# A change to a kernel

A Trainium2 kernel in Tile. Each change is traced through the code before it is run; then its result is given, and at the end why.

## The inputs

From the reference program:

~~~python
D_MODEL = 2048
BATCH = 1
SEQ = 512
DEPTH = 1
CTX_LEN = 256
GRID_W = 64
HEAD_DIM = 128
ATT_W = (3 * D_MODEL) // 4
N_Q_HEADS = ATT_W // HEAD_DIM
N_KV_HEADS = 4
Q_PER_KV = N_Q_HEADS // N_KV_HEADS
KV_W = N_KV_HEADS * HEAD_DIM
FNET_W = D_MODEL // 4
N_FNET_GROUPS = 4
FNET_GROUP = FNET_W // N_FNET_GROUPS
ROPE_THETA = 10000.0
ROPE_AXIS_DIM = HEAD_DIM // 2
ROPE_NFREQ = ROPE_AXIS_DIM // 2
Q_BLOCK = 128
EPS = 1e-6
OFF_Q = 0
OFF_K = OFF_Q + ATT_W
OFF_V = OFF_K + KV_W
OFF_ZA = OFF_V + KV_W
OFF_UB = OFF_ZA + ATT_W
OFF_ZB = OFF_UB + FNET_W
OFF_GA = OFF_ZB + FNET_W
OFF_GB = OFF_GA + D_MODEL
IN_W = OFF_GB + D_MODEL
R_ZA = 0
R_UB = OFF_UB - OFF_ZA
R_ZB = OFF_ZB - OFF_ZA
R_GA = OFF_GA - OFF_ZA
R_GB = OFF_GB - OFF_ZA
kernel_name = "hybrid_gqa_fnet_gated_dit_block"
_drawn_inputs = setup_inputs
def setup_inputs(seed: int = 0) -> dict:
    key = jax.random.key(seed)
    ks = jax.random.split(key, 16)
    f32 = jnp.float32
    nrm = lambda k, shape, s: jax.random.normal(k, shape, f32) * s
    return {
        "x": nrm(ks[0], (BATCH, SEQ, D_MODEL), 1.0),
        "c": nrm(ks[1], (BATCH, D_MODEL), 1.0),
        "ctx": nrm(ks[2], (BATCH, CTX_LEN, D_MODEL), 1.0),
        "c_ctx": nrm(ks[3], (D_MODEL,), 1.0),
        "w_ada": nrm(ks[4], (DEPTH, D_MODEL, 3 * D_MODEL), D_MODEL ** -0.5),
        "b_ada": nrm(ks[5], (DEPTH, 3 * D_MODEL), 0.01),
        "norm_g": 1.0 + nrm(ks[6], (DEPTH, D_MODEL), 0.01),
        "w_in": nrm(ks[7], (DEPTH, D_MODEL, IN_W), D_MODEL ** -0.5),
        "q_norm_g": 1.0 + nrm(ks[8], (DEPTH, HEAD_DIM), 0.01),
        "k_norm_g": 1.0 + nrm(ks[9], (DEPTH, HEAD_DIM), 0.01),
        "w_proj_a": nrm(ks[10], (DEPTH, ATT_W, D_MODEL), ATT_W ** -0.5),
        "w_proj_b": nrm(ks[11], (DEPTH, FNET_W, D_MODEL), FNET_W ** -0.5),
        "w_out": nrm(ks[12], (DEPTH, D_MODEL, D_MODEL), D_MODEL ** -0.5),
        "final_g": 1.0 + nrm(ks[13], (D_MODEL,), 0.01),
    }
def setup_inputs(seed=0):
    import zlib
    import numpy as np
    out = dict(_drawn_inputs(seed))
    spreads = {}
    factors = {'ctx': 5.043,
     'b_ada': 8.0,
     'norm_g': 8.0,
     'q_norm_g': 8.0,
     'k_norm_g': 8.0,
     'final_g': 5.567}
    for name, (base, spread) in spreads.items():
        noise = np.random.default_rng([zlib.crc32(name.encode()), seed]).standard_normal(out[name].shape)
        drawn = base * np.exp(spread * noise) if base else spread * noise
        out[name] = __import__('jax').numpy.asarray(drawn.astype(out[name].dtype))
    for name, factor in factors.items():
        out[name] = (out[name] * factor).astype(out[name].dtype)
    return out
~~~

## The kernel

This version passes the check below. Parts that the changes do not touch are left out, as marked.

~~~python
from contextlib import ExitStack
import numpy as np
import concourse.bass as bass
import concourse.tile as tile
from concourse import mybir
from concourse._compat import with_exitstack
from concourse.masks import make_identity
F32 = mybir.dt.float32
F32R = mybir.dt.float32r
ACT = mybir.ActivationFunctionType
ALU = mybir.AluOpType
AX = mybir.AxisListType
PSUM = bass.MemoryType.PSUM
DRAM = bass.MemoryType.DRAM
P = 128
D = 2048
T = 512
C = 256
KK = D // P
HD = 128
NH = 12
NKV = 4
GQ = NH // NKV
NKEY = T + C
KT = NKEY // P
EPS = 1e-6
GRID = 64
THETA = 10000.0
O_Q, O_K, O_V, O_ZA, O_UB, O_ZB, O_GA, O_GB, IN_W = 0, 1536, 2048, 2560, 4096, 4608, 5120, 7168, 9216
START = [O_UB + P * i for i in range(4)] + [O_ZB + P * i for i in range(4)]
NS = len(START)
# ... lines 32 to 38 stand in the diff
CHAIN = ((0, 0), (0, 1), (1, 1), (1, 0))
PRODUCTS = (("P1", "A11", 0, "a"), ("Q5", "Z5", 1, "b"), ("P2", "A12", ((1, 0),), "a"), ("Q6", "S2", 2, "b"),
            ("P7", "S3", ((0, 0),), "c"), ("Q3", "S4", ((1, 1),), "b"), ("Q4", "A22", 3, "c"))
ONE_GROUP = ("P1", "Q5", "P2", "Q6", "P7", "Q3", "Q4")
OUT_GROUP = ("P1", "P2", "Q5", "Q6", "P7", "Q3", "Q4")
BY_DVE_GATES, BY_DVE_OUT = (1,), ()
KINDS = ("qz", "qz", "qz", "gate", "gate", "kv", "gate", "gate")
NQZ, KV = 3, 5
LAST = len(KINDS) - 1
CTX_FORMS = ("A11", "Z5", "A12", "A22", "S3", "S2", "S4")
def context_piece(g, name, pc):
    n = 28 * (g - NQZ) + 4 * ONE_GROUP.index(name) + pc
    if n % 2 == 0 and 0 <= n < 8:
        return "cn", n // 2
    if n % 6 == 0 and 18 <= n < 42:
        return "cr", n // 6 - 3
CHUNKS = (0, 2, 1, 3)
BRANCH_A, BRANCH_B = (0, 1, 2, 3, 4, 5), (6, 7)
def between(g, name, pc):
    f, ready = {"P1": ("Z5", True), "Q5": ("S3", True), "P2": ("S2", pc > 1), "Q6": ("S4", False),
                "P7": ("S4", True)}.get(name, (None, True))
    return [(f, pc % 2, ready)] if f and g == 0 and (pc > 1 or name == "P2") else []
XCH = [(0, 2), (2, 2), (4, 4), (8, 4), (12, 2), (14, 2)]
def start_pieces():
    off, r = 0, []
    for p in STEPS:
        cols = p[1] * p[3] * P
        r.append((off, cols) + p)
        off += cols * P
    return r
@with_exitstack
def block_kernel(ctx, tc, xT, ctx_rows, ctx_toks, x, c_row, w_ss, w_gate, vecs, qkg, rope, dft_c, dft_s,
                 w_start, w_g, w_pab, w_o, final_g, out):
    nc = tc.nc
    sb = lambda name, bufs=1, side="left": ctx.enter_context(tc.tile_pool(name=name, bufs=bufs, side=side))
    def region(name, side="left", **kw):
        st = ExitStack()
        return st, st.enter_context(tc.tile_pool(name=name, bufs=1, side=side, **kw))
    const = sb("const")
    hm = sb("hm", KK)
    wp = sb("wp")
    fm = ctx.enter_context(tc.tile_pool(name="fm", bufs=1, reuse_waits="tile"))
    whole = {}
    for n, f in enumerate(("S3", "Z5")):
        for h in range(2):
            whole[f, h] = fm.tile([P, 4, 256], F32, tag=f"s{2 * n + h}", bufs=1, name=f"{f}{h}")
    dsc = ctx.enter_context(tc.tile_pool(name="dsc", bufs=1, space=DRAM))
    gs = dsc.tile([KK, P], F32, name="gs")
# ... lines 87 to 92 left out
    pss, ps = region("ps", None, space=PSUM)
    cnt = [0]
    def uid(s):
        cnt[0] += 1
        return f"{s}{cnt[0]}"
    turns = {}
    def slot(pool, shape, dt=F32):
        n = turns[pool] = turns.get(pool, -1) + 1
        return pool.tile([P] + list(shape), dt, tag=f"s{n % KK}", bufs=1, name=uid("s"))
    def hm_tile(shape, dt, name):
        return slot(hm, shape[1:], dt)
    def bank(shape=(P, 512)):
        return ps.tile(list(shape), F32, tag="b1", bufs=4, name=uid("pb"))
    def bank2():
        return ps.tile([P, 512], F32, tag="b2", bufs=2, name=uid("pd"))
    def bank3():
        return ps.tile([P, 512], F32, tag="b3", bufs=2, name=uid("pc"))
# ... lines 110 to 114 left out
    raw_pools, hl_pools = [(wp, RAW, "raw", RAW)], [wp] * HL
# ... lines 116 to 122 left out
    def start_load():
        e = todo[0]
        if callable(e):
            if e():
                todo.pop(0)
                return True
            return False
        used = [p for a in ahead for p, _ in a.raws]
        free = [p for p in raw_pools for _ in range(p[1] - used.count(p))]
        if len(e.parts) > len(free) or e.stage == 0 and (not chain or left[e.pc]):
            return False
        todo.pop(0)
        for p, src in zip(free, e.parts):
            raw = p[0].tile([P, 1024], F32, tag=p[2], bufs=p[3], name=uid("wr"))[:, : e.cols]
            asks[0].dma_start(raw if len(src.shape) == 2 else raw.rearrange("p (i j c) -> p i j c", i=4, j=2), src)
            e.raws.append((p, raw))
# ... lines 139 to 143 left out
    may, asks = [0], [nc.sync]
    def load_more():
        while todo and len(ahead) < 8 and may[0] and start_load():
            may[0] -= 1
# ... lines 148 to 154 left out
    def hl_tiles():
        hl_pools.append(hl_pools.pop(0))
# ... lines 157 to 161 left out
        return [pool.tile([P, 1024], F32R, tag=t, bufs=hl_pools.count(pool), name=uid("w" + t)) for t in ("hi", "lo")]
    last_split = [None]
    look = [1]
    def split_piece(e):
        if e.out is not None or e.kind == "raw":
            return
        raws = [r for _, r in e.raws]
        src = raws.pop(0) if e.stage is None else chain[e.pc]
# ... lines 170 to 180 left out
        if e.nxt is not None:
# ... lines 182 to 186 left out
    def get(key):
# ... lines 188 to 195 left out
        free.extend(p[0::2] for p, _ in e.raws if p in retired)
        return e.raws[0][1] if e.kind == "raw" else e.out
    def get_aside(key):
        while not any(e.key == key for e in ahead):
            assert start_load(), key
        e = next(e for e in ahead if e.key == key)
# ... lines 202 to 204 left out
    def slot_tile(p, shape, dt):
        return p[0].tile([P] + list(shape), dt, tag=p[1], bufs=1, name=uid("s"))
    def take(shape, dt=F32, pool=None):
        p = next((p for p in free if p[0] is pool), free[0])
# ... lines 209 to 212 left out
    def give(*ts):
        free.extend(home.pop(id(t))[0] for t in ts)
# ... lines 215 to 226 left out
    small = const.tile([P, 6 * KK], F32, name="small")
    nc.sync.dma_start(small, vecs)
    cvt, bada, ng = small[:, : 2 * KK], small[:, 2 * KK : 5 * KK], small[:, 5 * KK :]
    bsc1 = const.tile([P, KK], F32, name="bsc1")
    nc.vector.tensor_scalar(bsc1, bada[:, KK : 2 * KK], 1.0, None, op0=ALU.add)
    shift = const.tile([P, KK, 2], F32, name="shift")
    gain = const.tile([P, KK, 2], F32, name="gain")
    gcol = const.tile([P, KK], F32, name="gcol")
    gparts = const.tile([P, 2 * KK], F32, name="gparts")
    pairs = []
    hhi = [None] * KK
    hlo = [None] * KK
    for p in start_pieces():
        if p[2:5:2] == (KK - 4, 4):
            for q in range(2):
                stream(("dfts", q), dft_s[:, q], 1024, 2, "raw")
            stream(("dftc", 0), dft_c, 256, 1, "raw")
        stream(("start", p), w_start[p[0] : p[0] + P * p[1]].rearrange("(p c) -> p c", p=P), p[1], p[2 + 1])
    kept = {}
    def tiles(key):
        new = [take((1024,), F32R) for _ in range(2)]
        kept.setdefault(key, []).extend(new)
        return new
    def stream_product(name, g, w, by_dve):
        what = next(p[2] for p in PRODUCTS if p[0] == name)
# ... lines 252 to 261 left out
    flat = lambda v: v.rearrange("p t c -> p (t c)")
    def stream_keys(g):
        stream(("K", g), flat(k_d[g]), NKEY, KT, "raw")
        stream(("V", g), flat(v_d[g]), NKEY, KT, dst=lambda: tiles(g))
# ... lines 266 to 270 left out
    for g in range(LAST + 1):
        for name in ONE_GROUP:
            if (g, name) == (LAST, "Q4"):
                stream_keys(0)
            if g == KV:
                f = CTX_FORMS.index(next(f for n, f, _, _ in PRODUCTS if n == name))
                stream(("cf", name), cf_d[:, :, f].rearrange("i p j c -> p i j c"), 1024, 8, dst=ctx_tiles)
            stream_product(name, g, w_g[g], BY_DVE_GATES)
            for pc in range(4):
                p = context_piece(g, name, pc)
                if p:
                    src, cols = (ctx_toks[p[1]], 1024) if p[0] == "cn" else (ctx_rows[p[1]], 4 * C)
                    stream(p, src, cols, 1, "raw")
                    todo.insert(len(todo) - 4 + pc, todo.pop())
    for i in range(2):
        stream(("b", i), flat(b_d[i]), 1024, 2, dst=lambda: tiles("b"))
# ... lines 287 to 295 left out
    for name in OUT_GROUP:
        stream_product(name, 8, w_o[1], BY_DVE_OUT)
        if name in DONE:
            half, c = DONE[name]
            stream(("x", half, 2 + c), flat(x[half, 2 + c]), 1024, 1, "raw")
    for name in ONE_GROUP:
        stream_product(name, 9, w_o[0], BY_DVE_OUT)
        half, c = {"P2": (0, 0), "P7": (1, 1), "Q3": (1, 0)}.get(name, (0, 0))
        if name == "Q3":
            stream(("x", 0, 1), flat(x[0, 1]), 1024, 1, "raw")
            todo.insert(len(todo) - 5, todo.pop())
        if name in ("P2", "P7", "Q3"):
            stream(("x", half, c), flat(x[half, c]), 1024, 1, "raw")
    pst, ppool = region("part", "right")
    part = ppool.tile([P, NS, T], F32, name="part")
    pt = lambda i: part[:, i, :]
    pa, pap = region("pa", "right")
    xt = pap.tile([P, KK, T], F32, name="xt")
    def wada_load(kb, h):
        w = pap.tile([P, 8, 256], F32, tag="wada", bufs=4, name=uid("wa"))
        (nc.gpsimd if kb > 2 else nc.sync).dma_start(w, w_ss[kb, :, 8 * h : 8 * h + 8, :])
        return w
    for a, n in XCH:
        nc.sync.dma_start(xt[:, a : a + n, :], xT[:, a : a + n, :])
    c2 = pap.tile([P, KK, 32], F32, name="c2")
    nc.vector.memset(c2, 0.0)
    rt = pap.tile([P, 1], F32, name="rt")
    ce = pap.tile([P, 2 * KK], F32, name="ce")
# ... lines 324 to 327 left out
    nc.vector.tensor_tensor(c2[:, :, 0:2].rearrange("p k j -> p j k"),
                            cvt.rearrange("p (j k) -> p j k", j=2),
                            ce.rearrange("p (j k) -> p j k", j=2), op=ALU.mult)
    def token_norms():
        t = hm_tile([P, 2, T], F32, name=uid("nm"))
# ... lines 333 to 336 left out
        acc = bank2()
        for q in range(0, KK, 2):
            two = hm_tile([P, 2, T], F32, name=uid("sq"))
            a, b = two[:, 0, :], two[:, 1, :]
            nc.scalar.activation(a, xt[:, q, :], ACT.Square)
            if q in (4, 8, 10):
                nc.vector.tensor_tensor(b, xt[:, q + 1, :], xt[:, q + 1, :], op=ALU.mult)
            else:
                nc.scalar.activation(b, xt[:, q + 1, :], ACT.Square)
            nc.vector.tensor_tensor(a, a, b, op=ALU.add)
            nc.tensor.matmul(acc, ones, a, start=q == 0, stop=q == KK - 2)
        for t in range(4):
            k = slice(32 * t, 32 * t + 32)
            nc.scalar.activation(r[k], acc[k, t * P : t * P + P], ACT.Sqrt, bias=eps_t[k, 0:1], scale=1.0 / D)
        nc.vector.reciprocal(r, r)
        return pick, r
    def spread(pick, r):
        acc = bank3()
        for t in range(4):
            nc.tensor.matmul(acc[:, t * P : t * P + P], pick[:, t, :], r, start=True, stop=True)
        return acc
    wada = {(0, h): wada_load(0, h) for h in range(2)}
    may[0] = 3
    load_more()
    wada.update({(1, h): wada_load(1, h) for h in range(2)})
    may[0] = 1
    load_more()
    asks[0] = nc.scalar
    def make_h(hi, lo, src, rr, kb, j):
        tmp = src
        first = nc.vector.scalar_tensor_tensor(tmp, src, gain[:, kb, j : j + 1], rr, op0=ALU.mult, op1=ALU.mult)
        act = nc.scalar.activation(hi, tmp, ACT.Identity, bias=shift[:, kb, j : j + 1])
        second = nc.vector.scalar_tensor_tensor(lo, tmp, shift[:, kb, j : j + 1], hi.bitcast(F32),
                                                op0=ALU.add, op1=ALU.subtract)
        return first, second, act
    def matvec(acc, pieces):
        kk = 0
# ... lines 374 to 382 stand in the diff
        sp = acc[:, 256:]
        for i in range(2):
            turned = nc.tensor.transpose(sp[:, P * i : P * i + P], o[:, P * i : P * i + P], ident)
        if kb == 0:
            with tc.issue_after(turned.ins):
                rx0.append(spread(*norms))
            warm(3, o)
        r = pap.tile([P, 2, 2], F32, tag="ada_r", bufs=2, name=uid("adr"))
        nc.vector.tensor_reduce(r, sp.rearrange("p (h g r) -> p h r g", h=2, g=4)[:, :, 0:2, :], axis=AX.X, op=ALU.add)
        return r
    def warm(n, src):
        for _ in range(n):
            nc.tensor.matmul(wacc[:, :256], ones, src, start=True, stop=True)
    def start_work():
        def keep(dst, acc, first):
            if first:
                nc.scalar.copy(dst, acc)
            else:
                nc.vector.tensor_tensor(dst, acc, dst, op=ALU.add)
        sums_u = [bank() for _ in range(4)]
        for p in start_pieces():
            kb, nk, t, nt = p[2:]
            if (kb, t) == (KK - 4, 4):
                yield 0
            wh, wl = get(("start", p))
            for i in range(nt):
                whole_sum = t + i < 4
                acc = sums_u[t + i] if whole_sum else bank3()
                c = slice(P * i, P * i + P)
                for k in range(nk):
                    mm3(acc, wh[:, k, c], wl[:, k, c], hhi[kb + k], hlo[kb + k],
                        k == 0 and not (whole_sum and kb), k == nk - 1, cont=whole_sum and kb > 0)
                if not whole_sum or kb + nk == KK:
                    keep(pt(t + i), acc, kb == 0 or whole_sum)
# ... lines 417 to 427 stand in the diff
    norms = token_norms()
    modulation(0)
    def form_row(j):
        a, b = xt[:, j, :], xt[:, j + 8, :]
        h, i = divmod(j, 4)
        d = pap.tile([P, 1], F32, tag="d", bufs=2, name=uid("d"))
        nc.vector.tensor_tensor(d, shift[:, j, 0:1], shift[:, j + 8, 0:1], op=ALU.subtract)
        nc.vector.tensor_tensor(whole["S3", h][:, i, :], a[:, :256], a[:, 256:], op=ALU.subtract)
        nc.vector.scalar_tensor_tensor(whole["Z5", h][:, i, :], a[:, 256:], d, b[:, 256:], op0=ALU.add, op1=ALU.subtract)
    work = start_work()
# ... lines 438 to 444 stand in the diff
        ins = make_h(hhi[kb], hlo[kb], xt[:, kb, :], rx if kb else rx0[0], kb, 0)
        if kb >= 8:
            form_row(kb - 8)
        if kb == 0:
            nc.scalar.copy(rx, rx0[0])
            split_piece(ahead[0])
            with tc.issue_after(ins[1].ins):
                for e in ahead[1:3]:
                    split_piece(e)
        owed = 0
        for k, nk, t, nt in STEPS:
            if k + nk > kb:
                break
# ... lines 458 to 471 stand in the diff
    pa.close()
    rp = ctx.enter_context(tc.tile_pool(name="rp", bufs=1, reuse_waits="tile"))
    chain += [rp.tile([P, 1024], F32, name=f"R{pc}") for pc in range(4)]
    raw_pools += [(rp, 1, f"raw{i}", 1) for i in range(2)]
    fn, fnp = region("fn")
    uh = fnp.tile([P, 4, T], F32R, name="uh")
    ul = fnp.tile([P, 4, T], F32R, name="ul")
    fch = fnp.tile([P, 2, 256], F32R, name="fch")
    fsq = fnp.tile([P, 2, 2, 2, T], F32R, name="fsq")
    def halves(g):
        u2 = fnp.tile([P, T], F32, tag="u2", bufs=2, name=uid("u2"))
        nc.vector.tensor_tensor(u2[:, :256], part[:, g, :256], part[:, g, 256:], op=ALU.add)
        nc.vector.tensor_tensor(u2[:, 256:], part[:, g, :256], part[:, g, 256:], op=ALU.subtract)
        split_from(u2, uh[:, g, :], ul[:, g, :])
    for q in range(2):
        split_from(get(("dfts", q)).rearrange("p (m n) -> p m n", m=2), fsq[:, 0, q], fsq[:, 1, q])
    raw = get(("dftc", 0))
    split_from(raw, fch[:, 0, :], fch[:, 1, :])
    for g in range(4):
        halves(g)
    for _ in work:
        pass
    AH = {}
    def channels(g):
        ah = fnp.tile([P, 4, 256], F32R, tag="ah", bufs=2, name=uid("ah"))
        al = fnp.tile([P, 4, 256], F32R, tag="al", bufs=2, name=uid("al"))
        for m2 in range(2):
            acc = bank()
            for i in range(2):
                mt = 2 * m2 + i
                s = slice(mt * P, (mt + 1) * P)
                mm3(acc[:, 256 * i : 256 * i + 256], uh[:, g, s], ul[:, g, s], fch[:, 0, :], fch[:, 1, :], True, True)
            split_from(acc.rearrange("p (i n) -> p i n", i=2), ah[:, 2 * m2 : 2 * m2 + 2, :], al[:, 2 * m2 : 2 * m2 + 2, :])
        AH[g] = ah, al
    def positions(g):
        ah, al = AH.pop(g)
        acc = bank()
        for e in range(2):
            o = acc[:, 256 * e : 256 * e + 256]
            n = slice(256 * e, 256 * e + 256)
            for a in range(2):
                c = slice(128 * a, 128 * a + 128)
                for r in range(2):
                    mm3(o, ah[:, 2 * e + r, c], al[:, 2 * e + r, c], fsq[:, 0, a, r, n], fsq[:, 1, a, r, n],
                        a == 0 and r == 0, a == 1 and r == 1)
        alt = lambda v: v.rearrange("p (s e) -> p e s", e=2)
        nc.vector.scalar_tensor_tensor(alt(part[:, 4 + g, :]), acc.rearrange("p (e s) -> p e s", e=2), 1.0 / 256.0,
                                       alt(part[:, 4 + g, :]), op0=ALU.mult, op1=ALU.mult)
    def gate_b(g):
        z = part[:, 4 + g, :]
        e = fnp.tile([P, T], F32, tag="sil", bufs=1, name=uid("e"))
        nc.scalar.activation(e, z, ACT.Sigmoid)
        nc.vector.tensor_tensor(z, z, e, op=ALU.mult)
    channels(0)
    channels(1)
    for g in range(4):
        gate_b(g)
        positions(g)
        if g < 2:
            channels(g + 2)
    fn.close()
    for i in range(2):
        nc.gpsimd.dma_start(b_d[i], part[:, 4 + 2 * i : 6 + 2 * i, :])
    pst.close()
    pss.close()
    fm2 = ctx.enter_context(tc.tile_pool(name="fm2", bufs=1, reuse_waits="tile"))
    fms = [fm] * 4 + [fm2] * (KK - 4)
    turn_fm = [4]
# ... lines 540 to 547 stand in the diff
        if (f, h) == ("S4", 1):
            whole[f, h] = new_ev().rearrange("p t (j c) -> p (t j) c", j=2)
        c = slice(256, 512) if f == "S2" else slice(0, 256)
        for i in range(2):
            rows = slice(2 * i, 2 * i + 2)
            a, b = (v[:, :, c].bitcast(F32) for v in pairs[4 + 2 * h + i])
            o, v = whole[f, h][:, rows, :], src[:, rows, :]
            nc.vector.tensor_tensor(o, a, v, op=ALU.add if f == "S2" else ALU.subtract)
            nc.vector.tensor_tensor(o, o, b, op=ALU.add)
    def split_form(src):
        pair_of = []
        for _ in range(2):
            i = turn_fm[0] % KK if turn_fm[0] < KK else (2, 3, 0, 1)[turn_fm[0] % 4]
            turn_fm[0] += 1
            pair_of.append(slot_tile((fms[i], f"s{i}"), (4, 256), F32R))
        hi, lo = pair_of
# ... lines 564 to 569 stand in the diff
        return psp.tile([P, 2, 512], F32, tag=tag, bufs=2, name=uid(tag))
    forms = {"A11": [(hhi[j][:, :256], hlo[j][:, :256]) for j in range(8)],
             "A12": [(hhi[j + 8][:, :256], hlo[j + 8][:, :256]) for j in range(8)],
             "A22": [(hhi[j + 8][:, 256:], hlo[j + 8][:, 256:]) for j in range(8)]}
    jobs = []
    def job():
        if jobs:
            jobs.pop(0)()
    class Banks:
        def __init__(self):
            self.b = [pair("x") for _ in range(2)]
        def __getitem__(self, i):
            return self.b[i[1]][i[0], 0, i[2]]
    class Group:
        def __init__(self, g, forms, new, done, tags, last=None):
            self.g, self.forms, self.new, self.done, self.tags, self.last = g, forms, new, done, tags, last
            self.acc, self.V, self.more = {}, None, None
        def mm(self, a, form, j, t, w, start, stop, cont=False):
            s = slice(t * P, (t + 1) * P)
            ah, al = self.forms[form][j]
            mm3(a[:, t, :], ah[:, s], al[:, s], w[0][:, j % 2, :], w[1][:, j % 2, :],
                start, stop, cont)
        def run(self, name):
            form, which = next((f, c) for n, f, _, c in PRODUCTS if n == name)
            start = which not in self.acc
            if start:
                self.acc[which] = Banks() if self.last and which == "c" else pair(self.tags[which])
            a = self.acc[which]
            if name == "Q4" and self.last:
                return self.finish(a, form)
            if self.more:
                self.more.begin(name)
            for pc in range(4):
                w = get((name, self.g, pc))
# ... lines 604 to 615 left out
                p = None if self.last else context_piece(self.g, name, pc)
# ... lines 617 to 625 left out
            elif name == "P2":
                self.done(0, 0, a, None)
# ... lines 628 to 631 left out
            elif name == "P7" and self.last:
                for t in range(2):
                    sub(self.V[:, t, :], self.V[:, t, :], a[:, t, :])
                self.done(1, 1, self.V, self.V)
            elif name == "P7":
                sub(self.V, self.V, a)
                self.done(1, 1, self.V, self.V)
            elif name == "Q3":
                if not self.last:
                    sub(self.X, a, self.X)
                self.done(0, 1, a if self.last else self.X, self.X)
            elif name == "Q4":
                sub(self.Y, a, self.Y)
                self.done(1, 0, self.Y, self.Y)
            if self.more:
                self.more.end(name, which)
        def finish(self, a, form):
            w = []
            for t in range(2):
# ... lines 651 to 656 left out
                self.last(self.Y, a, t)
    def gate_done(half, c, v, t):
        t = new_ev() if t is None else t
        g = KINDS[: group.g].count("gate")
# ... lines 661 to 698 left out
    def qz_done(half, c, v, t):
        if c:
            e = pair("x" if half else "y")
# ... lines 702 to 704 left out
        else:
            r = rotated(half, v, pair("y"))
# ... lines 707 to 710 left out
    def kv_done(half, c, v, t):
        r = v.rearrange("p t (g d) -> p t g d", g=4) if c else rotated(half, v, pair("y", 1) if half else pair("x"))
        for b in range(2):
            nc.scalar.dma_start(by_group((v_d if c else k_d)[:, :, 2 * half + b, :]), r[:, b])
    class Context:
        def __init__(self):
            self.acc, self.e = pair("y"), flat(new_ev())
            self.X, self.Y = self.e[:, :512], self.e[:, 512:]
            t = rp.tile([P, 1024], F32, tag="raw1", bufs=1, name="cxe")
# ... lines 720 to 724 left out
        def products(self, name, which, pc, w, start):
            a = self.acc[:, 1 if which == "b" else 0, :]
# ... lines 727 to 731 left out
        def end(self, name, which):
            a = self.acc[:, 1 if which == "b" else 0, :]
# ... lines 734 to 766 left out
    def context_squares(i, raw):
        nc.scalar.activation(raw, raw, ACT.Square, accum_out=sums[:, i : i + 1])
# ... lines 769 to 774 left out
    def context_spread():
        acc = pair("y")[:, 0, :C]
        for b in range(2):
            nc.tensor.matmul(acc[:, b * P : b * P + P], ones, diag[:, b, :], start=True, stop=True)
        nc.scalar.copy(crs, acc)
    def context_row(i, raw):
        t, raw = cparts, raw.rearrange("p (b s c) -> p b s c", b=4, s=2)
        a11, a21, a12, a22, s3, s2, s4 = (t[:, f] for f in range(7))
        for j in range(2):
            for q in range(2):
                kb = 2 * i + j + 8 * q
                nc.vector.scalar_tensor_tensor(t[:, 2 * q : 2 * q + 2, j, :], raw[:, 2 * q + j], gain[:, kb, 1:2],
                                               crs.rearrange("p (s c) -> p s c", s=2), op0=ALU.mult, op1=ALU.mult)
        nc.vector.tensor_tensor(s3, a11, a21, op=ALU.subtract)
        for j in range(2):
            sa, sb = (shift[:, 2 * i + j + 8 * q, 1:2] for q in range(2))
            d = sums[:, 6 + j : 7 + j]
            nc.vector.tensor_tensor(d, sa, sb, op=ALU.subtract)
            for o, x, c, y, op in ((s2, a22, sb, s3, ALU.add), (s4, a12, sb, s2, ALU.subtract), (a21, a21, d, a22, ALU.subtract)):
                nc.vector.scalar_tensor_tensor(o[:, j], x[:, j], c, y[:, j], op0=ALU.add, op1=op)
        for j in range(2):
            sa, sb = (shift[:, 2 * i + j + 8 * q, 1:2] for q in range(2))
            nc.scalar.activation(a11[:, j], a11[:, j], ACT.Identity, bias=sa)
            nc.scalar.activation(t[:, 2:4, j, :], t[:, 2:4, j, :], ACT.Identity, bias=sb)
        nc.scalar.dma_start(cf_d[i], t)
    crow = [None, None]
    def load_row(half):
        row = crow[half] = take((1024,)) if half else rp.tile([P, 1024], F32, tag="raw1", bufs=1, name=uid("crow"))
        nc.gpsimd.dma_start(row, c_row[:, 1024 * half : 1024 * half + 1024].broadcast_to([P, 1024]))
    def silu_of_row(half):
        e, row = take((1024,)), crow[half]
        nc.scalar.activation(e, row, ACT.Tanh, scale=0.5)
        nc.vector.scalar_tensor_tensor(row, e, 1.0, row, op0=ALU.add, op1=ALU.mult)
        give(e)
    def ask_gate(q):
        todo.insert(0, Piece(("gate", q), [w_gate[q]], 1024, 1, "raw"))
        todo[0].aside = True
    def use_gate(q):
        w = get_aside(("gate", q))
        with tc.issue_after(last_split[0].ins):
            nc.vector.scalar_tensor_tensor(w, w, 0.5, crow[q // KK], op0=ALU.mult, op1=ALU.mult,
                                           accum_out=gparts[:, q : q + 1])
    qz, qs, kv = {}, {}, {}
# ... lines 818 to 826 stand in the diff
        split_from(tk[:, :NKEY], *(w[:, :NKEY] for w in keys))
        kv[g] = tuple(keys) + get(("V", g))
    def turn_queries(h, tq):
        for t in range(4):
            nc.tensor.transpose(tq[:, t * P : (t + 1) * P], qz[h][:, 0, t, :], ident)
        qs[h] = take((2, T), F32R)
        split_from(tq, qs[h][:, 0, :], qs[h][:, 1, :])
    load_rotations(qkg[:, 0:2, :])
    for g, kind in enumerate(KINDS):
        if g == 3:
            jobs += [lambda: None] * 8 + [context_norm, lambda: None, lambda: None, context_spread]
        elif g == KV:
            while jobs:
                job()
            assert not any(p[2] == "raw1" for e in ahead for p, _ in e.raws)
        elif g == KV + 1:
            qzs.close()
            gvs, gvp = region("gvp", "right", reuse_waits="tile")
            hl_pools += range(MORE_HL)
        group = Group(g, forms, new_ev, {"qz": qz_done, "kv": kv_done, "gate": gate_done}[kind], {"a": "x", "b": "y", "c": "x"})
        if g == KV:
            group.more = Context()
        for name in ONE_GROUP:
            if (g, name) == (0, "Q5"):
                hl_pools += range(MORE_HL)
                rotations(HD ** -0.5)
            elif (g, name) == (KV, "P1"):
                load_rotations(qkg[:, 2:4, :])
            elif (g, name) == (KV, "Q5"):
                rotations(1.0)
            elif (g, name) == (KV - 1, "Q3"):
                raw_pools.remove((rp, 1, "raw1", 1))
                hl_pools[:] = [p for p in hl_pools if not isinstance(p, int)]
            elif (g, name) == (KV + 1, "Q6"):
                raw_pools += [(rp, 1, "raw1", 1), (gvp, 2, "raw", 2)]
            elif (g, name) == (LAST, "P7"):
                raw_pools.pop()
                raw_pools.remove((rp, 1, "raw1", 1))
            elif (g, name) == (LAST, "Q3"):
                free += [(fms[i], f"s{i}") for i in (4, 5, 6, 7, 12, 13, 14, 15, 8, 9, 10, 11, 2, 3, 0, 1)]
                for h in range(2):
                    load_head(h)
            elif (g, name) == (LAST, "Q4"):
                hl_pools[:] = [p for p in hl_pools if not isinstance(p, int)]
                get_keys(0)
                jobs.append(lambda: turn_queries(0, pair("y")[:, 0, :]))
            group.run(name)
    gvs.close()
# ... lines 875 to 883 stand in the diff
        bsl = []
        for i in range(2):
            hi, lo = get(("b", i))
            bsl += [(hi[:, n, :], lo[:, n, :]) for n in range(2)]
        for n, j in enumerate(CHUNKS):
            w = [get(("pab", j, pc)) for pc in BRANCH_B]
            for t in range(4):
                if t % 2 == 0:
                    y = chain[2 * n + t // 2].rearrange("p (t c) -> p t c", t=2) if n < 2 else take((2, 512))
                    ybs[j, t // 2] = y
                acc = fill_acc
                s = slice(t * P, t * P + P)
                for k in range(4):
                    hi, lo = bsl[k]
                    mm3(acc, hi[:, s], lo[:, s], w[k // 2][0][:, k % 2, :], w[k // 2][1][:, k % 2, :], k == 0, k == 3)
                    if k < 3:
                        yield
                nc.scalar.copy(y[:, t % 2, :], acc)
                yield
        give(*kept.pop("b"))
    fl = filler()
    def fill(n):
        for _ in range(n):
            next(fl, None)
    probs, pts, branch = {}, {}, {}
    NSTEP = 4 * NH
    def scores(i):
        h, t = divmod(i, 4)
# ... lines 912 to 919 stand in the diff
        probs[i] = take((NKEY,))
        nc.scalar.activation(probs[i], sc[:, :NKEY], ACT.Exp, bias=mx[:, 0:1], accum_out=mx[:, 1:2])
        if t == 3:
            give(qs.pop(h))
    def divide(i):
        h, t = divmod(i, 4)
        z = qz[h][:, 1, t, :]
        r = stats[:, 4 * (i % 4) + 2 : 4 * (i % 4) + 3]
        nc.vector.reciprocal(r, stats[:, 4 * (i % 4) + 1 : 4 * (i % 4) + 2])
# ... lines 929 to 935 stand in the diff
            pts[i // 2] = [atp.tile([P, KT, 256], F32R, tag=n, bufs=2, name=uid(n)) for n in ("pth", "ptl")]
        c = slice((i % 2) * P, (i % 2) * P + P)
        split_from(tp[:, :NKEY].rearrange("p (k q) -> p k q", k=KT), *(w[:, :, c] for w in pts[i // 2]))
        give(p)
    def values(half):
        h, second = divmod(half, 2)
        vh, vl = kv[h // GQ][2:]
        pth, ptl = pts.pop(half)
        av = b1()
        for k in range(KT):
            mm3(av[:, :256], vh[:, k, :], vl[:, k, :], pth[:, k, :], ptl[:, k, :], k == 0, k == KT - 1)
        for t in range(2):
            nc.tensor.transpose(av[:, 256 + t * P : 256 + (t + 1) * P], qz[h][:, 1, 2 * second + t, :], ident)
        if second:
            give(qz.pop(h))
            if h % GQ == GQ - 1:
                give(*kept.pop(h // GQ))
        else:
            branch[h] = take((2, T))
        at, zt = (branch[h][:, i, 256 * second : 256 * second + 256] for i in range(2))
        nc.scalar.copy(zt, av[:, 256:])
        nc.vector.scalar_tensor_tensor(at, av[:, :256], 0.5, zt, op0=ALU.mult, op1=ALU.mult)
        if second:
            if h % 2 == 0:
                S[h // 2] = [take((2, T), F32R) for _ in range(2)]
            split_from(branch[h][:, 0, :], *(w[:, h % 2, :] for w in S[h // 2]))
            give(branch.pop(h))
    def products(j, accs):
        for pc in BRANCH_A:
            wh, wl = get(("pab", j, pc))
            sh, sl = S[pc]
            for t in range(4):
                s = slice(t * P, (t + 1) * P)
                for k in range(2):
# ... lines 970 to 976 stand in the diff
            if t == 1 and h + 2 < NH:
                load_head(h + 2)
            if i == 24:
                load_row(0)
            elif i == 28:
                silu_of_row(0)
            if i % 12 == 10 and i // 12 + 1 < NKV:
                get_keys(i // 12 + 1)
            scores(i)
        want = min(3 + 61 * (i + 1) // NSTEP, 64)
        if want > filled:
            fill(1)
            filled += 1
        if i % 2 == 0 and i >= 4:
            values((i - 4) // 2)
        if 1 <= i <= NSTEP:
            turn(i - 1)
            divide(i - 1)
        if t == 1 and h + 1 < NH:
            turn_queries(h + 1, b1())
        if want > filled:
            fill(want - filled)
# ... lines 999 to 1005 stand in the diff
            next(first)
    ats_.close()
    gp = ctx.enter_context(tc.tile_pool(name="gp", bufs=1, side="right", reuse_waits="tile"))
    free += [(gp, f"s{i}") for i in range(6)]
    def load_gate(which, half, j):
        t = take((2, 512), pool=gp)
        nc.gpsimd.dma_start(t, g_d[which, half, j].rearrange("p (t c) -> p t c", t=2))
        return t
    load_row(1)
    m = -1
    raws, merged, mf, comb = {}, {}, {n: [None] * 8 for n in ("A11", "A12", "A22") + FORMS}, {}
    held = {}
    def turn_merged(j, i, tag):
        tp = pair(tag)
        for b in range(2):
            for t in range(4):
                c = slice((2 * i + b) * P, (2 * i + b + 1) * P)
                nc.tensor.transpose(tp[:, b, t * P : (t + 1) * P], merged[j, t // 2][:, t % 2, c], ident)
        if i == 0:
            raws[j] = [take((4, 256)) for _ in range(2)]
        else:
            give(*(merged[j, h] for h in range(2) if id(merged[j, h]) in home))
        for h in range(2):
            nc.scalar.copy(raws[j][h][:, 2 * i : 2 * i + 2, :], tp[:, :, 256 * h : 256 * h + 256])
    def form(name, h):
        (a11, a21), (a12, a22) = raws[h], raws.get(h + 2, (None, None))
        dead = []
        if name == "S3":
            nc.vector.tensor_tensor(a11, a11, a21, op=ALU.subtract)
        elif name == "Z5":
            nc.vector.tensor_tensor(a21, a21, a22, op=ALU.subtract)
            dead = [a21]
        elif name == "S2":
            nc.vector.tensor_tensor(a11, a11, a22, op=ALU.add)
# ... lines 1040 to 1048 left out
        held[name, h] = hi, lo
# ... lines 1050 to 1054 left out
    raw_pools += extra
    for n, j in enumerate(CHUNKS):
        if n == 3:
            retired += extra
            for p in extra:
                raw_pools.remove(p)
                if not any(q == p for e in ahead for q, _ in e.raws):
# ... lines 1062 to 1064 left out
        accs = [pair("xy"[n % 2]) for _ in range(2)] if n else first_sums
        for pc, t in products(j, accs) if n else first:
# ... lines 1067 to 1084 left out
            if m == 18:
                nc.vector.tensor_tensor(gcol, gparts[:, :KK], gparts[:, KK:], op=ALU.add)
                nc.vector.tensor_tensor(gcol, gcol, bada[:, 2 * KK :], op=ALU.add)
                nc.gpsimd.dma_start(gs.rearrange("k p -> p k"), gcol)
                raw_pools.append((rp, 1, "raw1", 1))
# ... lines 1090 to 1125 left out
    def out_done(half, j, v, t):
# ... lines 1127 to 1135 left out
        t = new_o() if t is None else t
# ... lines 1137 to 1142 left out
    def rms(t):
        r = const.tile([P, 2], F32, tag="r", bufs=4, name=uid("r"))
# ... lines 1145 to 1161 left out
    class Rms:
        def __init__(self, t):
            self.t, self.r = t, const.tile([P, 2], F32, tag="r", bufs=4, name=uid("r"))
# ... lines 1165 to 1179 left out
    def last(Y, a, t):
# ... lines 1181 to 1194 left out
        with tc.manual_schedule(engines={mybir.EngineType.DVE, mybir.EngineType.Activation}):
            r2, r3 = Rms(2), Rms(3)
            for c, _ in half:
# ... lines 1198 to 1214 left out
    def free_form(name):
        for h in range(2):
            give(*held.pop((name, h)))
    more = (free.pop(0), free.pop(0))
# ... lines 1219 to 1222 left out
    last_group = Group(9, mf, new_o, out_done, {"a": "x", "b": "y", "c": "x"}, last)
    for name in ONE_GROUP:
# ... lines 1225 to 1230 left out
        free_form(next(f for n, f, _, _ in PRODUCTS if n == name))
# ... lines 1232 to 1251 left out
def _layout(x, c, ctx, c_ctx, w_ada, b_ada, norm_g, w_in, q_norm_g, k_norm_g, w_proj_a, w_proj_b, w_out, final_g):
    A = lambda v: np.ascontiguousarray(v)
    x, ctx, w_ada, w_in = (np.asarray(v)[0] for v in (x, ctx, w_ada, w_in))
    w_pa, w_pb, w_o = (np.asarray(v)[0] for v in (w_proj_a, w_proj_b, w_out))
    col = lambda v: np.asarray(v).reshape(KK, P).T
    rope, dft_c, dft_s = _constants()
    d = {}
    d["xT"] = A(x.T.reshape(KK, P, T).transpose(1, 0, 2))
    d["ctx_rows"] = A(ctx.T.reshape(2, 4, 2, P, C).transpose(1, 3, 0, 2, 4).reshape(4, P, 4 * C))
    d["ctx_toks"] = A(ctx.reshape(2, P, 2, 1024).transpose(0, 2, 1, 3).reshape(4, P, 1024))
    wk = w_ada.reshape(KK, P, 3, KK, P)
    d["w_ss"] = A(wk[:, :, :2].transpose(3, 1, 0, 2, 4).reshape(KK, P, KK, 2 * P))
    d["w_gate"] = A(w_ada[:, 2 * D :].reshape(2, 1024, KK, P).transpose(0, 2, 3, 1).reshape(2 * KK, P, 1024))
# ... lines 1265 to 1273 left out
    w3 = w_in.reshape(KK, P, IN_W)
    cols = lambda kb, nk, o, n: w3[kb : kb + nk, :, o : o + n].transpose(1, 0, 2)
    d["w_start"] = A(np.concatenate(
        [np.concatenate([cols(kb, nk, o, P) for o in START[t : t + nt]], axis=2).reshape(-1)
         for _, _, kb, nk, t, nt in start_pieces()]))
# ... lines 1279 to 1301 left out
~~~

## The check

Each version is built for the chip and then run in the instruction-level simulator with its race detector on. The run must end, and the outputs must be finite and agree with the reference within bounds. A version can fail by a data race, a semaphore race, a deadlock, NaN or inf, wrong values, a read of memory that it has not written, or a refusal by the build. The simulator fills memory that was never written with NaN and refuses most reads of bytes that still belong to an earlier tile. Tile gives a tile its slot at its first write; tiles of one tag take their slots in the order in which the code first writes them, while other ready work may be reordered; a deadlock over slots is found when the kernel is built.

## Change 1, to the kernel above

~~~diff
--- before.py
+++ after.py
@@ -32,7 +32,7 @@
 STEPS = ([(0, 1, 0, 2), (0, 1, 2, 6)] + [(k, 1, 0, 8) for k in range(1, 4)]
          + [(k, 2, t, 4) for k in range(4, 12, 2) for t in (0, 4)] + [(12, 2, 0, 4), (14, 2, 0, 4)]
          + [(12, 4, t, 2) for t in (4, 6)])
-ASK, SPLIT = (*range(1, 11), 12, 13, 14, 15), (*range(2, 13), 14)
+ASK, SPLIT, MORE_RAW = (*range(1, 11), 12, 13, 14, 15), (*range(2, 13), 14), 88
 RAW = 4
 HL, MORE_HL = 3, 2
 FORMS = ("Z5", "S2", "S3", "S4")
@@ -374,9 +374,10 @@
         for w in pieces:
             for k in range(w.shape[1]):
                 j = kk % 4
-                nc.tensor.matmul(acc[32 * j : 32 * j + 32, :256], c2[:, kk, :], w[:, k, :],
-                                 start=kk < 4, stop=kk >= KK - 4)
+                last = nc.tensor.matmul(acc[32 * j : 32 * j + 32, :256], c2[:, kk, :], w[:, k, :],
+                                        start=kk < 4, stop=kk >= KK - 4)
                 kk += 1
+        return last
     def columns(acc, kb):
         o = pap.tile([P, 256], F32, tag="ada_o", bufs=2, name=uid("ado"))
         nc.scalar.copy(o, acc[:, :256])
@@ -417,11 +418,12 @@
                 yield 3 * nk
     def modulation(kb):
         acc = bank2()
-        matvec(acc, [wada.pop((kb, h), None) or wada_load(kb, h) for h in range(2)])
+        last = matvec(acc, [wada.pop((kb, h), None) or wada_load(kb, h) for h in range(2)])
         sp = columns(acc, kb)
         nc.vector.tensor_scalar(shift[:, kb, :], sp[:, 0, :], bada[:, kb : kb + 1], None, op0=ALU.add)
         nc.vector.tensor_scalar(gain[:, kb, :], sp[:, 1, :], bsc1[:, kb : kb + 1], ng[:, kb : kb + 1],
                                 op0=ALU.add, op1=ALU.mult)
+        return last
     wacc = bank3()
     rx = pap.tile([P, T], F32, name="rx")
     rx0 = []
@@ -438,7 +440,7 @@
     done = 0
     for kb in range(KK):
         if kb:
-            modulation(kb)
+            last_mv = modulation(kb)
         if kb % 2 == 0:
             pairs.append([hm_tile([P, 2, T], F32R, name=uid(n)) for n in ("hh", "hl")])
         hhi[kb], hlo[kb] = (t[:, kb % 2, :] for t in pairs[-1])
@@ -458,14 +460,21 @@
             owed += 3 * nk * nt
         lim = min(owed, done + 32)
         while done < lim:
-            done += next(work)
+            with ExitStack() as line:
+                if False:
+                    line.enter_context(tc.issue_after(last_mv.ins))
+                done += next(work)
         with tc.issue_after(ins[1].ins), tc.issue_after(ins[2].ins):
             if kb in SPLIT:
                 split_piece(next(e for e in ahead if e.out is None))
+            if kb == MORE_RAW:
+                raw_pools.insert(0, (pap, 2, "raw", 2))
             if kb in ASK:
-                may[0] = 1
+                may[0] = ASK.count(kb)
                 load_more()
                 assert not may[0]
+            if kb == ASK[-1]:
+                pass
     may[0], asks[0], look[0] = 1 << 30, nc.sync, 4
     while next(work):
         pass
@@ -540,8 +549,9 @@
     evs, evp = region("evp", "right", reuse_waits="tile")
     new_ev = lambda: evp.tile([P, 2, 512], F32, tag="ev", bufs=4, name=uid("ev"))
     qzs, qzp = region("qzp", "right", reuse_waits="tile")
-    psp = ctx.enter_context(tc.tile_pool(name="psp", bufs=1, space=PSUM, reuse_waits="tile"))
+    pgs, psp = region("psp", None, space=PSUM, reuse_waits="tile")
     last_y = [0]
+    banks = []
     rows4 = lambda hi, lo: [(hi[:, j, :], lo[:, j, :]) for j in range(4)]
     def make_form(f, h):
         whole[f, h] = src = whole.pop(("S3" if f == "S2" else "S2", h))
@@ -564,6 +574,10 @@
         split_from(src, hi, lo)
         return rows4(hi, lo)
     def pair(tag, skip=0):
+        if banks:
+            last_y[tag == "x"] += 1
+            b = 2 * (last_y[tag == "x"] % 2) + (4 if tag == "y" else 0)
+            return banks[0][:, b : b + 2, :] if b < 6 else banks[1]
         if tag == "y":
             last_y[0] += 1 + skip
             return psp.tile([P, 2, 512], F32, tag=f"y{last_y[0] % 2}", bufs=1, name=uid(tag))
@@ -818,9 +832,13 @@
     def load_head(h):
         qz[h] = take((2, 4, HD))
         nc.gpsimd.dma_start(qz[h], qz_d[h])
+    turn_wide = [0]
+    def next_wide():
+        turn_wide[0] += 1
+        return wide[turn_wide[0] % 3]
     def get_keys(g):
         raw = get(("K", g))
-        tk = flat(pair("x"))
+        tk = next_wide() if g else flat(pair("x"))
         for t in range(KT):
             nc.tensor.transpose(tk[:, t * P : (t + 1) * P], raw[:, t * P : (t + 1) * P], ident)
         keys = tiles(g)
@@ -875,9 +893,13 @@
     evs.close()
     free += [(hm, f"s{(9 + i) % KK}") for i in range(KK)]
     ats_, atp = region("atp", "right", reuse_waits="tile")
-    turned_y = last_y[0] % 2
-    both = pair("y")
-    fill_acc, b1 = both[:, 0, :], lambda: both[:, 1, :]
+    pgs.close()
+    psq = ctx.enter_context(tc.tile_pool(name="psq", bufs=1, space=PSUM, reuse_waits="tile"))
+    whole_psum = psq.tile([P, 8, 512], F32, name="banks")
+    banks += [whole_psum[:, :6, :], whole_psum[:, 6:, :]]
+    last_y[:] = [0, 0]
+    wide = [flat(banks[0])[:, NKEY * i : NKEY * i + NKEY] for i in range(4)]
+    fill_acc, b1 = banks[1][:, 0, :], lambda: banks[1][:, 1, :]
     assert not any(p[0] is gvp or p[2] == "raw1" for e in ahead for p, _ in e.raws)
     ybs, S = {}, {}
     def filler():
@@ -912,8 +934,9 @@
         kh, kl = kv[h // GQ][:2]
         s = slice(t * P, (t + 1) * P)
         qh, ql = qs[h][:, 0, s], qs[h][:, 1, s]
-        sc = flat(pair("x"))
-        for a, b in ((0, 512), (512, 768)):
+        sc = next_wide()
+        m = 512 if sc is not wide[1] else 256
+        for a, b in ((0, m), (m, NKEY)):
             mm3(sc[:, a:b], qh, ql, kh[:, a:b], kl[:, a:b], True, True)
         mx = stats[:, 4 * (i % 4) : 4 * (i % 4) + 4]
         nc.vector.tensor_reduce(mx[:, 0:1], sc[:, :NKEY], axis=AX.X, op=ALU.max, negate=True)
@@ -929,7 +952,7 @@
         nc.vector.tensor_scalar(z, z, r, None, op0=ALU.mult)
     def turn(i):
         p = probs.pop(i)
-        tp = flat(psp.tile([P, 2, 512], F32, tag=f"y{turned_y}", bufs=1, name=uid("tp")))
+        tp = wide[3]
         for k in range(KT):
             nc.tensor.transpose(tp[:, k * P : (k + 1) * P], p[:, k * P : (k + 1) * P], ident)
         if i % 2 == 0:
@@ -970,7 +993,8 @@
                     mm3(accs[t // 2][:, t % 2, :], sh[:, k, s], sl[:, k, s], wh[:, k, :], wl[:, k, :],
                         pc == 0 and k == 0, pc == BRANCH_A[-1] and k == 1)
                 yield pc, t
-    filled = 0
+    fill(2)
+    filled = 2
     for i in range(NSTEP + 3):
         h, t = divmod(i, 4)
         if i < NSTEP:
@@ -999,7 +1023,7 @@
             filled = want
         if i == NSTEP - 1:
             fill(1)
-            first_sums = [pair("x") for _ in range(2)]
+            first_sums = [banks[0][:, 2 * b : 2 * b + 2, :] for b in range(2)]
             first = products(CHUNKS[0], first_sums)
         if NSTEP > i - 2 >= NSTEP - 3:
             next(first)
~~~

### Trace

1. The hunks in order.
   - `MORE_RAW` = 88 joins the tuple of `ASK, SPLIT`.
   - `matvec` and `modulation` return the last matmul.
   - The main loop keeps it as `last_mv`. It gains an `ExitStack` with `if False`, a test `kb == MORE_RAW`, `may[0] = ASK.count(kb)`, and a `pass`.
   - `psp` becomes a region that can be closed, and `banks = []` appears. `pair` gets a branch for when `banks` is filled.
   - `next_wide` is added, and `get_keys` uses it for g > 0.
   - After `evs.close()`, `pgs.close()` ends `psp`. `psq` holds one tile [P, 8, 512], sliced into `banks`, `wide`, `fill_acc` and `b1`.
   - `scores` takes `next_wide()` with a split column `m`, and `turn` takes `wide[3]`.
   - `fill(2)` precedes the loop with `filled = 2`, and `first_sums` becomes fixed slices.

2. Early hunks. `kb` runs 0 to 15, so `kb == MORE_RAW` never holds. `ASK` holds each number once, so `ASK.count(kb)` is 1 inside `if kb in ASK`, as before. `if False` means that `last_mv` is never read, so its absence at kb = 0 raises nothing. `last` in `matvec` and `modulation` is local to each and does not touch the later `def last`. The instruction stream of this part is unchanged.

3. Pool lifetime. `region("psp", None, space=PSUM, reuse_waits="tile")` has the same form as the `ps` region. Is any `psp.tile` reached after `pgs.close()`? `turn` no longer calls it. `pair` reaches it only when `banks` is empty, and `banks +=` directly follows the close. The lambda `turn_queries(0, pair("y")[:, 0, :])` is queued before the last `group.run`. `scores(0)` needs `qs[0]`, and no later line shown runs that job, so it runs inside that group. Closed.

4. Space. 8 × 512 × 4 = 16384 bytes per partition, which is exactly the 16 KiB of PSUM. `pss` was closed earlier and `psp` is closed here, and no other PSUM pool is printed. The tile fits with nothing over. Its first write is `fill(2)`, into bank 6. It must wait for every old `psp` tile, and all readers of those stand earlier in the code and need nothing from `psq`. No cycle forms.

5. Layout of `wide`, in fp32 columns of the six banks:
   - `wide[0]` is 0..767, bank 0 and the first half of bank 1.
   - `wide[1]` is 768..1535, the second half of bank 1 and bank 2.
   - `wide[2]` is 1536..2303, bank 3 and the first half of bank 4.
   - `wide[3]` is 2304..3071, the second half of bank 4 and bank 5.

   Does a matmul cross a bank? With m = 512, `wide[0]` gives 0..511 and 512..767; `wide[2]` gives 1536..2047 and 2048..2303. With m = 256, `wide[1]` gives 768..1023 and 1024..1535. Every piece stays inside one bank. `sc is not wide[1]` compares the list's own object, which `next_wide` returns unsliced. The 128-column transposes start at multiples of 128, so none straddles. The third `wide` ends at 2304 ≤ 3072, and the fourth at 3072 exactly.

6. Shared banks and written-bits. Bank 1 serves scores in `wide[0]` and `wide[1]`; bank 4 serves `wide[2]` and `turn`. Could one group's start spoil another? The Trainium skill's PSUM page says that a first matmul clears bits over the whole bank but not data, so a finished group keeps its sums. Each `mm3` here starts and stops within one call, and the next write to that bank comes after it in code. Two TensorE instructions on one bank of one tensor keep queue order, so a transpose of `turn` does not slip between an `mm3`'s matmuls. Finished halves survive.

7. Bank collisions. Exp on ScalarE may read `wide[2]` in bank 4 while the split of `wide[3]` or TensorE touches the other half. The Trainium skill's PSUM page makes even disjoint columns of one bank an error when two engines overlap. Formerly these were separate tiles in separate banks. Now they lie in one tensor, and Tile orders every pair of engines in a same bank within a tensor. The sharing costs time, and it is ordered.

8. Rotation by hand. `next_wide` first yields index 1, then 2, 0, 1. i = 0 takes `wide[1]`, i = 1 `wide[2]`, i = 2 `wide[0]`. At i = 10 `get_keys(1)` takes one turn, and `scores(10)` the next. A new write to a `wide` overlaps the reads of three turns earlier, and the dependency tracking by region holds it until the maximum and the exp are done. `turn` always writes `wide[3]`, after the previous split by the same rule. `kv` for g > 0 is written before `scores(12)` reads it.

9. Filler count. Each chunk has 4 t × (3 + 1) = 16 yields, 64 in all. Formerly the loop reached 64 and `fill(1)` at i = 47 ran the final `give`. Now 2 come early: at i = 0 `want` = 3 + 61//48 = 4, so two more are issued; at i = 47 `want` = 64. The total is the same. `fill(2)` moves `get(("b", i))` and the first `pab` ahead of `scores(0)`. No other `get` stands between, so the stream order is kept; only the order of `take` may shift. Bank 6's sum is touched by nobody else while it is open, as `b1` is bank 7.

10. `first`. At i = 47, 48, 49 the `next(first)` calls open banks 0 to 3. Scores for 47 come earlier in that trip, and no scores follow. `turn(47)` at i = 48 uses banks 4 and 5, and `values` uses bank 7. Banks 0 to 3 stay undisturbed while their sums are open.

11. `pair` after the change. `last_y` is reset to `[0, 0]`, so index 1 exists. "x": counts 1, 2 give b = 2, 0. "y": counts 1, 2 give b = 6 (`banks[1]`) and 4. Chunk n = 1 takes banks 6-7 and 4-5, n = 2 takes 2-3 and 0-1 if two "x" turns came between. The results are slices, and `Banks` and `Group.mm` only index them. `skip` is dropped, but its printed use is in `kv_done`, before `banks` exists.

12. Can a short "x" pair alias a long sum? Formerly "x" took either free slot of two; now it alternates strictly. Group 8 takes a and c as "x", and group 9 takes a, then two for c. Group 9's fourth and fifth lie over c of group 8 and its own a, which ends at P2. Those are finished. The tags given to `turn_merged` near group 8 are in lines left out; the printed lines show no overlap.

13. Weighing. No printed line gives a missing order, an unwritten read or a bank-crossing matmul. The riskiest new access is the bank shared by `wide[2]` and `wide[3]`; same-bank serialisation inside the one tile `whole_psum`, with groups closed per call, settles it. What remains is the hidden choice of tags in the output phase. The forecast is that the check passes.

Verdict before the run: it passes the check (chance of passing: 80 in 100).

### Result

The version passed the check.

## Why change 1 passed

A near version deadlocked:

~~~text
DeadlockException: Deadlock detected!
Tile wr242_1345 (needed by I-1346, InstDMACopy from kernel.py::137) is waiting for a slot of tag 'raw' of pool 'wp' (bufs=4); all of that tag's slots are held by wr173_926, wr184_984, wr230_1283, wr237_1311.
If the tiles on a line above must be live at the same time, raise bufs= for their tag or give some of them another tag.
  line 1322, in kernel: with tile.TileContext(nc) as tc:
~~~

From that version to this one:

~~~diff
--- before.py
+++ after.py
@@ -33,5 +33,5 @@
          + [(k, 2, t, 4) for k in range(4, 12, 2) for t in (0, 4)] + [(12, 2, 0, 4), (14, 2, 0, 4)]
          + [(12, 4, t, 2) for t in (4, 6)])
-ASK, SPLIT, MORE_RAW = (*range(1, 9), 9, 9, 10, 10, 11, 12), (*range(2, 13), 14), 8
+ASK, SPLIT, MORE_RAW = (*range(1, 11), 12, 13, 14, 15), (*range(2, 13), 14), 88
 RAW = 4
 HL, MORE_HL = 3, 2
@@ -475,5 +475,5 @@
                 assert not may[0]
             if kb == ASK[-1]:
-                raw_pools.pop(0)
+                pass
     may[0], asks[0], look[0] = 1 << 30, nc.sync, 4
     while next(work):
~~~

`MORE_RAW` is 88 while `kb` stops at 15, so `raw_pools.insert(0, (pap, 2, "raw", 2))` never runs. `ASK` holds 14 distinct numbers, so `ASK.count(kb)` is 1 in every asking trip and the streamed loads keep their order and their four `wp` slots.

The near version also asked 14 times, but finished by `kb` = 12, with two asks at 9 and two at 10, against 11 asks by then here. It offered two `pap` slots from `kb` = 8 and dropped them at 12. Its build stopped with `wr242_1345` waiting for tag `raw` of pool `wp`, all four slots held. The deciding rule comes from that message: a tile whose tag has no releasable slot cannot be placed. The message names only this wait. The rest of the cycle is likely the earlier loads, some in a pool that `pa.close()` ends, holding back the splits that would free the slots. No program was built, so nothing reached a chip.

The other risk, eight banks in `whole_psum`, did not show as a fault in this run. The split `m = 512 if sc is not wide[1] else 256` keeps each piece in one bank, and each `mm3` into a `wide` slice starts and stops in its call. The language's rule that same-bank accesses by two engines within a tensor are serialised orders the engines against each other. Two TensorE accesses to one bank of that tensor get queue order only. The pass is a simulator result; a chip was not run.

The trace in hindsight. The forecast was right. Step 2 decided the part that the near version's run tests: the insert never fires and each ask counts once. Steps 5 and 7 to 10 closed the rest of the new bank layout; its columns, the 64 filler yields and banks 0 to 3 for `first` recount correctly.

Step 12 is false in "Group 9's fourth and fifth": by its own count group 9 takes three "x" pairs, one for a and two for c. They are the fourth and fifth only when group 8's two are counted first.

Step 4's "It must wait for every old `psp` tile" was a guess about `reuse_waits="tile"`. Step 12 rested on left-out lines for group 8 and `turn_merged`. The result settles its doubt about overlapping sums for the simulator. Step 3's queued job needs no run: `scores(0)` reads `qs[0]`, and no line printed between the last `group.run` and `scores(0)` runs a job.

To carry over. When a change adds or drops a staging pool or moves load requests earlier, check which trips really run it and whether loads still pending can release their slots before the next tile of the same tag is written. When banks are merged into one tile, check every slice against the bank edges and every open sum against the next start in its bank.
